# A change to a kernel

A Trainium2 kernel in raw Bass. Each change is traced through the code before it is run; then its result is given, and at the end why.

## The inputs

From the reference program:

~~~python
D_MODEL = 1024
BATCH = 1
SEQ = 256
DEPTH = 1
N_META = 16
CHUNK = 128
META_PAD = (-N_META) % CHUNK
RET_HEADS = 8
RET_DK = 64
RET_DV = 128
RET_QK_W = RET_HEADS * RET_DK
RET_V_W = RET_HEADS * RET_DV
MLA_HEADS = 8
MLA_Q_RANK = 384
MLA_KV_RANK = 256
MLA_NOPE = 64
MLA_ROPE = 32
MLA_DV = 64
MLA_QK = MLA_NOPE + MLA_ROPE
D_FF = ((-(-8 * D_MODEL // 3) + 255) // 256) * 256
ROPE_BASE = 10000.0
RMS_EPS = 1e-6
GN_EPS = 1e-5
SPLIT_SIZES = (RET_QK_W, RET_QK_W, RET_V_W, RET_V_W, MLA_Q_RANK, MLA_KV_RANK, MLA_ROPE, D_MODEL, D_MODEL)
SPLIT_IDX = tuple(int(s) for s in np.cumsum(SPLIT_SIZES)[:-1])
D_IN = int(sum(SPLIT_SIZES))
DEPTH_2 = 2
N_EVEN = (DEPTH_2 + 1) // 2
N_ODD = DEPTH_2 // 2
MIX_W = D_MODEL
A_WIDTH = MIX_W // 2
A_GROUPS = 8
A_GDIM = A_WIDTH // A_GROUPS
B_WIDTH = MIX_W // 2
B_HEADS = 8
B_HDIM = B_WIDTH // B_HEADS
QBLOCK = 128
C_HEADS = 4
C_V = MIX_W // C_HEADS
C_QK = C_V // 2
C_CHUNK = 128
CONV_W = 4
D_FF_2 = 4 * D_MODEL
EPS = 1e-6
def setup_inputs(seed=0):
    out = dict(first_inputs(seed))
    for name, value in second_inputs(seed + 1).items():
        if name != "x":
            out[name + "_2"] = value
    return out
def setup_inputs(seed=0):
    import zlib
    import numpy as np
    out = dict(_drawn_inputs(seed))
    spreads = {}
    factors = {'norm_mix_w': 2.985,
     'ret_gn_w': 6.405,
     'mla_q_norm_w': 8.0,
     'mla_kv_norm_w': 8.0,
     'norm_ffn_w': 3.245,
     'sg_ln_g_2': 3.972,
     'sg_ln_b_2': 8.0,
     'sb_q_norm_g_2': 5.48,
     'sb_k_norm_g_2': 5.459,
     'od_conv_b_2': 8.0,
     'od_i_b_2': 64.0,
     'od_out_norm_g_2': 3.643}
    for name, (base, spread) in spreads.items():
        noise = np.random.default_rng([zlib.crc32(name.encode()), seed]).standard_normal(out[name].shape)
        drawn = base * np.exp(spread * noise) if base else spread * noise
        out[name] = jnp.asarray(drawn.astype(out[name].dtype))
    for name, factor in factors.items():
        out[name] = (out[name] * factor).astype(out[name].dtype)
    return out
~~~

## The kernel

This version passes the check below. Parts that the changes do not touch are left out, as marked.

~~~python
from contextlib import ExitStack
import concourse.bass as bass
from concourse import mybir
F32 = mybir.dt.float32
F32R = mybir.dt.float32r
ALU = mybir.AluOpType
ACT = mybir.ActivationFunctionType
AX_X = mybir.AxisListType.X
P = 128
D = 1024
KT = D // P
S = 256
META = 16
L = S + META
# ... lines 15 to 24 left out
LINE = 2 * S
REACH = S + P
COPIES = 32
# ... lines 28 to 30 left out
for _name, _w in (("ident", 128), ("ones", 128), ("pick2", 34), ("neg_tri", 128), ("neg_ones", 1),
                  ("rot_ret", 128), ("rot_mla", 128), ("cos_ret", L), ("sin_ret", L), ("cos_mla", L),
                  ("sin_mla", L), ("centre", 128), ("pick1", 33)):
    CONST_COLS[_name] = (_at, _w)
    _at += _w
N_CONST = _at
# ... lines 37 to 43 stand in the diff
PAR_COLS = {}
# ... lines 45 to 51 stand in the diff
REGION = {"f1": 3136, "f2": 2176, "f3": 2112, "f4": 2112, "f5": 2048, "f6": 2304}
class Lane:
    def __init__(self, engine, sems, step):
        self.engine, self.sems, self.step = engine, sems, step
# ... lines 56 to 59 left out
    def post(self, ins, name):
        ins.then_inc(self.sems[name], 1)
        self.here[name] = self.here.get(name, 0) + 1
        self.engine.wait_ge(self.sems[name], self.value(name))
    def run(self, ins):
        self.post(ins, self.step)
# ... lines 66 to 86 left out
def plan_chunks(w):
    chunks, index = [], {}
    def add(name, *parts):
        index[name] = len(chunks)
        chunks.append(parts)
    def cols(ap, c0, width, kt=KT):
        v = ap.rearrange("(k p) n -> p k n", p=P)
        return (lambda m: v[:, :, c0:c0 + width]), kt, width
# ... lines 95 to 113 left out
    def hidden_stream(tag, n, up, down):
        for k in range(n):
            add(f"{tag}A{k}", *up(k))
            if k >= 1:
                add(f"{tag}B{k - 1}", *down(k - 1))
        add(f"{tag}B{n - 1}", *down(n - 1))
    def up_cols(ap, width):
        v = ap.rearrange("(k p) n -> p k n", p=P)
        return lambda k: ((lambda c: v[:, :, bass.ds(c * width, width)]), KT, width, k)
    def down_rows(ap, kt):
        v = ap.rearrange("(b k p) n -> b p k n", p=P, k=kt)
        return lambda k: ((lambda c: v[bass.ds(c, 1)].rearrange("b p k n -> (b p) k n")), kt, D, k)
    gate, upp = up_cols(w["w_ffn_gate"][0], 128), up_cols(w["w_ffn_up"][0], 128)
    half = w["w_ffn_down"][0]
    ffn_down = down_rows(half, 1)
    hidden_stream("ffn", D_FF // P, lambda k: (gate(k), upp(k)), lambda k: (ffn_down(k),))
# ... lines 130 to 132 left out
    for j in (2, 3, 0, 1):
        add(f"za{j}", cols(ev, 256 * j, 256))
    stripe("sv", ev, 2048, 2)
    stripe("eo", w["ev_w_out_2"][0], 0, 4)
# ... lines 137 to 145 stand in the diff
    n1, n2 = up_cols(w["mlp_w1_2"][1], 256), down_rows(w["mlp_w2_2"][1], 2)
    hidden_stream("m1", D_MLP // 256, lambda k: (n1(k),), lambda k: (n2(k),))
    return chunks, index
def build(nc, w, params, consts, late, ln_gb, out):
    chunks, index = plan_chunks(w)
# ... lines 151 to 157 left out
    with ExitStack() as ctx:
        def sb(name, shape, dt=F32):
            return ctx.enter_context(nc.sbuf_tensor(name, shape, dt))
        sems = Sems(lambda name: ctx.enter_context(nc.semaphore(name)))
# ... lines 162 to 164 left out
        x_all = sb("x_all", [P, KT, L])
        x2 = x_all[:, :, META:L]
        u = sb("u", [P, 2, KT, L], F32R)
# ... lines 168 to 170 left out
        par = sb("par", [P, N_PAR])
        r_all = sb("r_all", [P, 3, L])
        kr = sb("kr", [P, L])
        small = sb("small", [P, 72])
        reg = {k: sb(k, [P, n]) for k, n in REGION.items()}
        proj = ctx.enter_context(nc.psum_tensor("proj", [P, 4, 512], F32))
        aux = ctx.enter_context(nc.psum_tensor("aux", [P, 4, 512], F32))
        def C(name):
            a, n = CONST_COLS[name]
            return cst[:, a:a + n]
        def V(name, j=0):
            a, _ = PAR_COLS[name]
            return par[:, a + j:a + j + 1]
        late_at = CONST_COLS["rot_ret"][0]
        def LC(name):
            a, n = LATE_COLS[name]
            return cst[:, late_at + a:late_at + a + n]
        def f(name, a, *dims):
            n = 1
            for d in dims:
                n *= d
            ap = reg[name][:, a:a + n]
            if len(dims) == 1:
                return ap
            if len(dims) == 2:
                return ap.rearrange("p (a b) -> p a b", a=dims[0])
            return ap.rearrange("p (a b c) -> p a b c", a=dims[0], b=dims[1])
        def W(part, n, off, kt, cols):
            t = (whi, wlo)[part]
            return t[:, n % RING, off:off + kt * cols].rearrange("p (k n) -> p k n", k=kt)
# ... lines 201 to 206 stand in the diff
        def by_head(ap):
            heads = ap.rearrange("p (k h c) -> p k h c", k=3, h=4)
            return [heads[:, :, :, 0:64], heads[:, :, :, 64:96]]
        def bc(ap, n):
            return ap[:, None, :].to_broadcast([ap.shape[0], n, ap.shape[1]])
        eps, gn_eps, one = small[:, 0:1], small[:, 1:2], small[:, 2:3]
        lg_meta, lg_fwd, lg_bwd = small[:, 4:6], small[0:8, 6:7], small[0:8, 7:8]
        mx, nb = [[small[:, a + 2 * e:a + 2 * e + 2] for e in range(2)] for a in (20, 24)]
        low_tok, rq_tok, neg_rq = small[:, 58:61], small[:, 28:30], small[:, 61:63]
# ... lines 216 to 224 stand in the diff
        gains_and_eps, eps_sq = small[:, 8:16], small[:, 3:4]
        x_tok = f("f1", 0, 3, D)
        warm = f("f3", 0, P)
        sq = f("f2", 0, KT, L)
# ... lines 229 to 231 left out
        rv_tok, rv_meta = f("f1", 0, 2, D), f("f1", 2 * D, 2, P)
# ... lines 233 to 235 left out
        line, gamma = f("f6", 0, LINE)[0:8], f("f6", LINE, LINE)[0:8]
        rel_meta = f("f5", 0, S)
        sd = f("f6", 0, 2, 2, S)
        sd_meta = f("f6", 4 * S, 2, S)
        rows16 = f("f6", 2048, S)
        d_sq = f("f2", 0, 8, S)
        free = cst[:, N_CONST:N_CONST + N_FREE]
        dec_pairs = [f("f6", 6 * S, 2, REACH), free.rearrange("p (a t) -> p a t", a=2), f("f1", 2304, 2, REACH)]
# ... lines 244 to 266 left out
        gamma_rows = nc.dram_tensor("gamma_rows", [HEADS, COPIES, LINE], F32).ap()
        block = ctx.enter_context(nc.Block())
        FFN = dict(tag="ffn", n=D_FF // P, kt=1, k0=0)
# ... lines 270 to 272 left out
        loop_last = [index[f"{d['tag']}B{d['n'] - 1}"] for d in (FFN, M0, M1)]
# ... lines 274 to 279 left out
        turns_of_banks = []
        for n in range(len(chunks)):
            if n not in in_loop and n not in kept_by_scalar:
                turns_of_banks.append(n)
                turns_of_banks += shared_turns.get(n, [])
        order = {n: j for j, n in enumerate(turns_of_banks)}
        bank_turn = {tag: (order[g - 1] + 1) % 2 for tag, g in loop_first.items()}
        def ckv_split(a, k):
            flat = v_all[:, a, 3:8, :].rearrange("p k t -> p (k t)")
            return flat[:, k * L:(k + 1) * L]
        @block.sync
        def _(sp):
            def load(n, i=None):
# ... lines 293 to 295 left out
                for part in chunks[n]:
# ... lines 297 to 299 left out
                    for rows in ((0, P),) if n != in_halves else ((0, P // 2), (P // 2, P)):
                        rows = slice(*rows)
                        sp.dma_start(dst[rows], src(c)[rows]).then_inc(sems[f"raw_landed{n % RING}"], 16)
                    off += kt * width
            x, meta = w["x"][0], w["meta_tokens"]
            first = chunks[0][0][0](None)
            for half, x_sem, w_sem in ((0, "x_left", "first_left"), (1, "x_right", "raw_landed0")):
# ... lines 307 to 311 left out
                sp.dma_start(raw[:, 0, 1024 * half:1024 * half + 1024].rearrange("p (k n) -> p k n", k=4),
                             first[:, 4 * half:4 * half + 4]).then_inc(sems[w_sem], 16)
# ... lines 314 to 329 left out
            for d, tag in ((FFN, "ffn"), (M0, "m0"), (M1, "m1")):
# ... lines 331 to 338 left out
                if tag == "ffn":
                    sp.wait_ge(sems["merged"], 1)
                    sp.dma_start(f("f6", 0, 8, P), w["sg_w_2"][0].rearrange("g t s -> t g s")).then_inc(sems["sg_in"], 16)
                    sp.dma_start(f("f6", 1024, 2, 512), ln_gb).then_inc(sems["sg_in"], 16)
# ... lines 343 to 348 left out
        def _(pe):
            mm = nc.tensor.matmul
            def split_mm(o, w_of, x_of, kt, first=True, last=True, skip=False, gate=None):
                ins = None
                for k in range(kt):
                    if gate:
                        gate(k)
                    for j, (a, b) in enumerate(((0, 0), (0, 1), (1, 0))):
                        ins = mm(o, w_of(a, k), x_of(b, k), start=first and k == 0 and j == 0,
                                 stop=last and k == kt - 1 and j == 2, skip_group_check=skip)
                return ins
# ... lines 360 to 366 left out
            def read_out(name):
                pe.wait_ge(sems["proj_free"], order[index.get(name, name)] + 1)
            def begin(n):
                if not isinstance(n, str):
                    pe.wait_ge(sems["lo_ready"], n + 1)
                m = order[n]
                if m >= 2:
                    pe.wait_ge(sems["proj_free"], m - 1)
                return m, 2 * (m % 2)
            def finish(ins):
                ins.then_inc(sems["chunk_used"], 1)
            def by_pair(norm_no, **sums):
                def gate(k):
                    if k % 2 == 0:
                        if norm_no and k:
                            square_pair(k // 2 - 1, norm_no, **sums)
                        if norm_no and k == 6:
                            square_pair(3, norm_no, **sums)
                        pe.wait_ge(sems["u_ready"], 4 * norm_no + k // 2 + 1)
                return gate
            def project(name, blocks=2, src=u, t0=0, t=L, kt=KT, width=256, m=P, step=P, off=0, gate=None, between=None):
                n = index[name]
                _, b = begin(n)
                for j in range(blocks):
                    ins = split_mm(proj[0:m, b + j, 0:t],
                                   lambda a, k: W(a, n, off, kt, width)[:, k, j * step:j * step + m],
                                   lambda a, k: src[:, a, k, t0:t0 + t], kt, gate=gate if j == 0 else None)
                    if between and j == 0:
                        between()
                finish(ins)
            def project_tokens(name, width=256, gate=None):
                n = index[name]
                _, b = begin(n)
                for j in range(2):
                    ins = split_mm(proj[:, b + j, 0:width],
                                   lambda a, k: u[:, a, k, META + j * P:META + (j + 1) * P],
                                   lambda a, k: W(a, n, 0, KT, width)[:, k, :], KT, gate=gate if j == 0 else None)
                finish(ins)
            def square_pair(c, norm_no, tokens=S, second=False):
                pe.wait_ge(sems["sq_ready"], 4 * norm_no + c + 1)
                for k in (2 * c, 2 * c + 1):
                    weights = gains_and_eps[:, k:k + 1].to_broadcast([P, P]) if second else C("ones")
                    ins = mm(aux[:, 0, 0:tokens], weights, sq_of(tokens)[:, k, :], start=k == 0, stop=k == KT - 1,
# ... lines 410 to 412 left out
            def square_half(c, norm_no):
                pe.wait_ge(sems["sq_ready"], 4 * norm_no + 2 * c + 2)
                for k in range(4 * c, 4 * c + 4):
                    part = slice(32 * (k % 4), 32 * (k % 4) + 32)
                    ins = mm(aux[part, 0, 0:S], C("ones")[:, 0:32], sq_of(S)[:, k, :], start=c == 0, stop=c == 1, skip_group_check=True)
# ... lines 418 to 424 stand in the diff
                    if k in (4, 6):
                        square_half(k // 2 - 2, norm_no)
                    if k % 2 == 0:
                        pe.wait_ge(sems["u_ready"], 4 * norm_no + k // 2 + 1)
                return gate
            def first_sums():
                for k in range(KT):
                    ins = mm(aux[:, 1, 0:S], C("ones"), sq_of(S)[:, k, :], start=k == 0, stop=k == KT - 1)
                ins.then_inc(sems["first_sums"], 1)
            def turn_norm(norm_no):
                pe.wait_ge(sems["rms_ready"], norm_no + 1)
                for b in range(2):
                    ins = mm(aux[:, 0, b:b + 1], r_all[0:1, 0, b * P:(b + 1) * P], C("ones")[0:1, 0:1], start=True, stop=True)
                ins.then_inc(sems["r_turned"], 1)
            def sq_of(tokens):
                return sq if tokens == L else f("f2", 0, KT, S)
# ... lines 441 to 444 left out
            for k in range(KT):
# ... lines 446 to 450 left out
                    ins = nc.tensor.transpose(turned(k)[:, t:t + m], x_tok[0:m, b, k * P:(k + 1) * P], C("ident")[0:m, 0:m])
                ins.then_inc(sems["x_turned"], 1)
            pe.wait_ge(sems["first_left_lo"], 1)
            for k0 in (0, 4):
                if k0:
                    pe.wait_ge(sems["lo_ready"], 1)
                for j in range(2):
                    for k in range(k0, k0 + 4, 2):
                        if j == 0:
                            pe.wait_ge(sems["u_ready"], k // 2 + 1)
# ... lines 461 to 463 left out
            pe.wait_ge(sems["x_ready"], KT)
# ... lines 465 to 468 left out
            ins.then_inc(sems["sum_parts"], 1)
            def token_sums(k):
                if k == 4:
                    pe.wait_ge(sems["parts_kept"], 1)
# ... lines 473 to 620 left out
                        ins = nc.tensor.transpose(o, prob[:, h % 2, b, t:t + m], C("ident"))
# ... lines 622 to 636 left out
            def half_chunk(name, j):
                n = index[name]
                tokens, t0 = (u, META) if name[0] == "g" else (v, 0)
                if j == 0:
                    pe.wait_ge(sems["lo_ready"], n + 1)
                    pe.wait_ge(sems["proj_free"], max(order[n] - 1, order["uk2"] + 1))
# ... lines 643 to 651 left out
            def spread_pair(i):
                m, _ = begin(f"sp{i}")
                for e in range(2):
                    h = 2 * i + e
                    row = 32 * (h % 4) + h // 4
                    pick = spread_r[:, row:row + 1].to_broadcast([P, P])
# ... lines 658 to 674 left out
            for a in range(4):
                first, second = f"gr{2 * a}" if a < 2 else f"ro{2 * a - 4}", f"gr{2 * a + 1}" if a < 2 else f"ro{2 * a - 3}"
# ... lines 677 to 723 left out
            def hidden_layer(d, norm_no):
# ... lines 725 to 774 left out
                pe.wait_ge(sems["proj_free"], order[g - 1])
                up(g, 0, gate=by_half(norm_no), between=lambda: whole_sum(norm_no))
                pe.wait_ge(sems["proj_free"], order[g - 1] + 1)
                up(g + 1, 1)
                pe.wait_ge(sems["rms_ready"], norm_no + 1)
# ... lines 780 to 801 left out
                ins = nc.tensor.transpose(aux[:, 2 + g // 4, (g % 4) * P:(g % 4 + 1) * P], f("f6", 0, 8, P)[:, g, :], C("ident"))
# ... lines 803 to 820 left out
            sb_q, sb_k, sb_v = f("f3", 0, 4, S), f("f3", 1024, 4, S), f("f5", 0, 2, 512)
# ... lines 822 to 879 left out
            begin("yb")
# ... lines 881 to 885 left out
            b = begin(n)[1]
            for k0 in (0, 4):
                for j in range(2):
                    for k in range(k0, k0 + 4, 2):
                        if j == 0 and k == 0:
                            read_out("ya_turn")
                        if j == 0 and k == 4:
                            pe.wait_ge(sems["yb_ready"], 1)
                        if j == 0 and k == 6:
                            read_out("yb")
                        ins = split_mm(proj[:, b + j, 0:S], lambda a, q: W(a, n, 0, KT, 256)[:, k + q, j * P:(j + 1) * P],
                                       lambda a, q: v[:, a, k + q, :], 2, first=k == 0, last=k == 6, skip=True)
            finish(ins)
            for c in range(1, 4):
# ... lines 900 to 913 stand in the diff
            for b in range(2):
                ins = nc.tensor.transpose(aux[:, 0, b * P:(b + 1) * P], rows[:, 0, b * P:(b + 1) * P], C("ident"))
            ins.then_inc(sems["a_turned"], 1)
            project_tokens("ov1")
            pe.wait_ge(sems["a_cols_ready"], 1)
            for j in range(2):
                for h in range(4):
                    head = slice(32 * h, 32 * h + 32)
                    ins = mm(aux[:, h, j * S:(j + 1) * S], LC("pick_head")[head], rows[head, 1 + j, :], start=True, stop=True)
            ins.then_inc(sems["o_spread"], 1)
            project("qk1", t0=META, t=S)
            oqk = f("f3", 0, 8, S)
            ov = f("f5", 0, 2, D)
# ... lines 927 to 982 left out
        def _(eng):
# ... lines 984 to 989 left out
                    eng.wait_ge(sems["chunk_used"], at(lambda m: m - RING + 1, n, i))
# ... lines 991 to 997 left out
            def pump(n):
                while done[0] <= min(n + AHEAD, len(chunks) - 1):
                    split(done[0])
                    done[0] += 1
            def root(src, dst, scale, eps_ap, name):
                A.post(act(dst, src, ACT.Sqrt, bias=eps_ap, scale=scale), name)
            def table_for(func):
                A.run(act(small[:, 17:18], one, func))
            def read_out(name):
                eng.wait_ge(sems["proj_free"], order[index.get(name, name)] + 1)
            nc.scalar.dma_start(cst[:, 0:2 * P], consts[:, 0:2 * P]).then_inc(sems["ident_in"], 16)
            nc.scalar.dma_start(par[:, :], params).then_inc(sems["par_in"], 16)
# ... lines 1010 to 1029 left out
            eng.wait_ge(sems["sum_parts"], 1)
# ... lines 1031 to 1033 left out
            def load_decays(a):
                for q in range(0, P, COPIES):
                    rows = bass.AP(gamma_rows.tensor, 2 * a * COPIES * LINE + P - 1 - q, [[LINE - 1, COPIES], [COPIES * LINE, 2], [1, REACH]])
                    nc.scalar.dma_start(dec_pairs[a % 3][q:q + COPIES], rows).then_inc(sems[f"dec_landed{a}"], 16)
# ... lines 1038 to 1086 left out
            def gate(j):
# ... lines 1088 to 1101 left out
                eng.wait_ge(sems["chunk_used"], index["uv"] + 1)
# ... lines 1103 to 1109 left out
                eng.wait_ge(sems["chunk_used"], index["gr3"] + 1)
# ... lines 1111 to 1114 left out
                eng.wait_ge(sems["chunk_used"], n + 1)
# ... lines 1116 to 1135 left out
            eng.wait_ge(sems["chunk_used"], index["uv"] + 1)
# ... lines 1137 to 1141 left out
            for a in range(4):
                first, second = index["gr0"] + 2 * a, index["gr0"] + 2 * a + 1
# ... lines 1144 to 1164 left out
            for j in range(4):
                eng.wait_ge(sems["merged"], j + 1)
                A.post(act(v[:, 0, 2 * j:2 * j + 2, :], yr[:, 2 * j:2 * j + 2], ACT.Copy, scale=0.5), "merged_hi")
# ... lines 1168 to 1170 left out
            def norm(source, gain, norm_no, eps_ap=eps):
                for c in range(4):
                    if isinstance(source, str):
                        if c == 3:
                            table_for(ACT.Sqrt)
                        pump(index[f"{source}{min(c + 1, 3)}"])
                        read_out(f"{source}{c}")
                    else:
                        eng.wait_ge(sems["x_new"], 4 * source + c + 1)
                    pair = x2[:, 2 * c:2 * c + 2, :]
                    for k in (2 * c, 2 * c + 1):
                        A.post(act(u[:, 0, k, META:L], x2[:, k, :], ACT.Copy, scale=gain(k)), "u_hi")
# ... lines 1183 to 1194 stand in the diff
                g = loop_first[tag]
                def step(n, k, i=None):
                    if i is not None:
# ... lines 1198 to 1205 left out
                        eng.wait_ge(sems["chunk_used"], at(lambda m: m + 1, n, i))
# ... lines 1207 to 1209 left out
                            eng.wait_ge(sems["chunk_used"], at(lambda m: m, g + 2 * k - 1, i))
                    if tag == "ffn":
                        eng.wait_ge(sems["ffn_gate_scaled"], kk(1))
                        A.post(act(proj[:, 2 * ((k + bank_turn[tag]) % 2), 0:S], f("f1", 0, S), ACT.Tanh, scale=0.5), "ffn_gate_tanh")
# ... lines 1214 to 1280 left out
            table_for(ACT.Gelu_apprx_tanh)
            read_out("za1")
            A.post(act(za[:, :, 0:512], za[:, :, 0:512], ACT.Gelu_apprx_tanh), "gelu_ready")
            table_for(ACT.Exp)
# ... lines 1285 to 1288 left out
            table_for(ACT.Exp)
# ... lines 1290 to 1296 left out
                eng.wait_ge(sems["sb_out"], a + 1)
                bank = proj[:, 2 * (order["yb"] % 2) + a, :].rearrange("p (b t) -> p b t", b=2)
                A.post(act(v[:, 0, 4 + 2 * a:6 + 2 * a, :], bank, ACT.Copy), "y_even_hi")
# ... lines 1300 to 1314 stand in the diff
                eng.wait_ge(sems["conv_ready"], j + 1)
                pair = slice(2 * QK_ORDER[j], 2 * QK_ORDER[j] + 2)
                A.post(act(th[:, pair, :], conv_out[:, pair, :], ACT.Tanh, scale=0.5), "conv_tanh")
            def conv_first(j):
                c = QK_ORDER[j]
                read_out(f"qk{c}")
                for k in (2 * c, 2 * c + 1):
                    A.post(act(conv_out[:, k, :], f("f1", 0, 8, S + 3)[:, k, 0:S], ACT.Identity, bias=V("conv_b", k), scale=V("conv_w", k)),
                           "conv_first")
            def weight_exps():
                eng.wait_ge(sems["o_spread"], 1)
                for h in range(4):
                    w = f("f6", 384 * h, 384)
                    A.run(act(w[:, 0:S], aux[:, h, 0:S], ACT.Relu, bias=neg_a[:, h:h + 1]))
# ... lines 1329 to 1335 stand in the diff
            pump(index["qk2"])
            conv_tanh(0)
# ... lines 1338 to 1346 left out
            def o_squares(h):
                eng.wait_ge(sems["o_num"], h + 1)
                for k in (2 * h, 2 * h + 1):
                    A.run(act(f("f1", 0, 8, S)[:, k, :], aux[:, 3, (k % 2) * S:(k % 2 + 1) * S], ACT.Copy, scale=V("on", k)))
# ... lines 1351 to 1354 left out
            def o_gate(h):
                read_out(f"og{h}")
# ... lines 1357 to 1400 left out
        def _(eng):
# ... lines 1402 to 1405 left out
            def tt(o, a, b, op):
                return ve.tensor_tensor(o, a, b, op)
            def stt(o, a, s, b, op0, op1):
                return ve.scalar_tensor_tensor(out=o, in0=a, scalar=s, in1=b, op0=op0, op1=op1)
            def ts(o, a, s, op, s2=None, op2=None):
                return ve.tensor_scalar(o, a, s, s2, op) if op2 is None else ve.tensor_scalar(o, a, s, s2, op, op2)
# ... lines 1412 to 1421 left out
            def pump(n):
                while done[0] <= min(n + AHEAD, len(chunks) - 1):
                    split(done[0])
                    done[0] += 1
            def arrive(name, urgent=False):
                n = index[name]
                if not urgent:
                    pump(n)
                eng.wait_ge(sems["chunk_used"], n + 1)
                return 2 * (order[n] % 2)
            def freed(ins):
                B.post(ins, "proj_free")
# ... lines 1434 to 1449 left out
            def lo_pair(c, gain, norm_no, x=x2, t0=META):
                for k in (2 * c, 2 * c + 1):
                    eng.wait_ge(sems["u_hi"], 8 * norm_no + k + 1)
# ... lines 1453 to 1581 left out
                    eng.wait_ge(sems["chunk_used"], index["uk"] + 1)
# ... lines 1583 to 1650 left out
            B.run(ve.tensor_copy(spread_r, C("ident")))
# ... lines 1652 to 1654 left out
            for a in range(4):
                first, second = index["gr0"] + 2 * a, index["gr0"] + 2 * a + 1
# ... lines 1657 to 1688 left out
                    eng.wait_ge(sems["chunk_used"], n + 1)
# ... lines 1690 to 1729 left out
            rms, half_rms = r_all[:, 0, 0:S], r_all[:, 1, 0:S]
            def token_factors(no):
                eng.wait_ge(sems["r_turned"], no)
                B.post(ve.tensor_copy(r_tok, aux[:, 0, 0:2]), "r_tok_ready")
            def norm_scale(norm_no):
                eng.wait_ge(sems["root_ready"], norm_no + 3)
                B.post(ve.reciprocal(rms, rms), "rms_ready")
            def hidden_layer(d, no, gain=None, norm_no=None):
# ... lines 1738 to 1747 left out
                    eng.wait_ge(sems["chunk_used"], at(lambda m: m + 1, n, i))
# ... lines 1749 to 1781 left out
                for c in range(4 if gain else 0):
                    if c < 3:
                        eng.wait_ge(sems["down_bank"], 3 * no + c + 1)
                    else:
                        eng.wait_ge(sems["chunk_used"], g + 2 * n_h)
                    pair = x2[:, 2 * c:2 * c + 2, :]
                    B.post(tt(pair, pair, auxh[:, 2 * c:2 * c + 2, :], ALU.add), "x_new")
                    if gain and c:
# ... lines 1790 to 1796 stand in the diff
            rf = r_all[:, 1, 0:S]
            norm_scale(2)
            pre = (f("f1", 0, 4, S), f("f1", 1024, 4, S))
            fin = (f("f3", 0, 4, S), f("f3", 1024, 4, S))
            B.run(ts(qg8, V("sb_q"), 0.125, ALU.mult))
            def qk_raw(j, c, urgent=False):
                b = arrive(f"{'sq' if j == 0 else 'sk'}{c}", urgent=urgent)
                freed(tt(pre[j][:, 2 * c:2 * c + 2, :], proj[:, b:b + 2, 0:S], bc(rms, 2), ALU.mult))
            def final_scale(k0, k1):
                for k in range(k0, k1):
                    B.run(stt(x2[:, k, :], x2[:, k, :], V("final", k), rf, ALU.mult, ALU.mult))
            qk_raw(0, 0, urgent=True)
            eng.wait_ge(sems["late_in"], 16)
            B.run(ve.reduce_sum(small[:, 54:58], C("ident").rearrange("p (g c) -> p c g", g=4)[:, 0:4], AX_X))
            B.run(ve.tensor_copy(f("f5", 0, 4, 64), small[:, 54:58][:, :, None].to_broadcast([P, 4, 64])))
            B.run(ve.tensor_copy(ident_r, C("ident")))
            B.run(ts(mask_r, LC("mask_strict")[:, 0:P], 1.0, ALU.subtract, MASKED, ALU.mult))
# ... lines 1814 to 1872 left out
            for g in range(8):
                c = slice(g * 64, (g + 1) * 64)
                m = proj[:, pb + g // 4, (g % 4) * P:(g % 4 + 1) * P].rearrange("p (b c) -> p b c", b=2)
                ins = stt(vg[:, :, c], m, V("sg_b", g), za[:, :, c], ALU.add, ALU.mult)
                if g < 7:
                    B.run(ins)
            freed(ins)
            sb_soft(2)
            sb_soft(3)
            value_part(1, urgent=True)
            eng.wait_ge(sems["y_even_hi"], 1)
            pb = 2 * (order["ya_turn"] % 2)
            freed(tt(v[:, 1, 0:4, :], proj[:, pb:pb + 2, :].rearrange("p a (b t) -> p (a b) t", b=2), hi32(v[:, 0, 0:4, :]), ALU.subtract))
            for a in range(2):
                eng.wait_ge(sems["y_even_hi"], a + 2)
                bank = proj[:, 2 * (order["yb"] % 2) + a, :].rearrange("p (b t) -> p b t", b=2)
                pair = slice(4 + 2 * a, 6 + 2 * a)
                B.post(tt(v[:, 1, pair, :], bank, hi32(v[:, 0, pair, :]), ALU.subtract), "proj_free" if a else "yb_ready")
# ... lines 1891 to 1924 stand in the diff
                for k in (2 * c, 2 * c + 1):
                    o = conv_out[:, k, :]
                    eng.wait_ge(sems["conv_first"], 2 * QK_ORDER.index(c) + k % 2 + 1)
                    for q in range(1, 4):
                        if q > 1:
                            B.run(ins)
                        ins = stt(o, conv_in[:, k, q:q + S], V("conv_w", 8 * q + k), o, ALU.mult, ALU.add)
# ... lines 1932 to 1934 left out
            def conv_silu(c):
                t = conv_out[:, 2 * c:2 * c + 2, :]
                eng.wait_ge(sems["conv_tanh"], QK_ORDER.index(c) + 1)
                B.post(stt(t, f("f2", 0, 8, S)[:, 2 * c:2 * c + 2, :], 1.0, t, ALU.add, ALU.mult), "conv_done")
            ov, osd_of = f("f5", 0, 2, D), lambda h: f("f6", 1536 + 384 * (h % 2), 384)
            ow = lambda h: f("f6", 384 * h, 384)
            oh, og = f("f1", 0, 8, S), f("f4", 0, 8, S)
            dmax, mean = r_all[:, 1, 0:S], r_all[:, 2, 0:S]
            def v_part(c):
                per_token(f"ov{c}", lambda j: ov[:, j, c * 256:(c + 1) * 256], urgent=True)
# ... lines 1945 to 1952 left out
            def o_denominator(h):
                eng.wait_ge(sems["o_den"], h + 1)
                B.run(stt(dmax, aux[:, 2, 0:S], -1.0, f("f1", 2072, 4, S)[:, h, :], ALU.mult, ALU.max))
                B.run(tt(dmax, aux[:, 2, 0:S], dmax, ALU.max))
                B.post(stt(dmax, dmax, EPS, dmax, ALU.mult, ALU.mult), "o_max")
            def o_mean(h):
                eng.wait_ge(sems["o_sum"], h + 1)
                B.post(stt(mean, aux[:, h % 2, 0:S], 1.0 / 256, dmax, ALU.mult, ALU.add), "o_mean")
            def o_norm(h):
# ... lines 1962 to 1964 left out
                B.run(tt(t, t, bc(mean, 2), ALU.mult))
            def y_value(h):
                t = oh[:, 2 * h:2 * h + 2, :]
                eng.wait_ge(sems["gate_tanh"], 13 + h)
                B.post(stt(t, og[:, 2 * h:2 * h + 2, :], 1.0, t, ALU.add, ALU.mult), "y_odd_val")
            def y_lo(h):
                eng.wait_ge(sems["y_odd_hi"], h + 1)
                pair = slice(2 * h, 2 * h + 2)
                B.post(stt(v[:, 1, pair, :], oh[:, pair, :], 0.5, hi32(v[:, 0, pair, :]), ALU.mult, ALU.subtract), "y_odd_ready")
            def weight_mask():
                eng.wait_ge(sems["ow_exp"], 1)
# ... lines 1976 to 1982 stand in the diff
            qk_part(2)
            eng.wait_ge(sems["a_turned"], 1)
            B.post(ts(neg_a, aux[:, 0, 0:S:32], -1.0, ALU.mult), "a_cols_ready")
            conv_silu(0)
            pump(index["qk2"])
            v_part(1)
# ... lines 1989 to 1994 left out
            v_part(2)
# ... lines 1996 to 2003 left out
            v_part(3)
# ... lines 2005 to 2041 left out
            eng.wait_ge(sems["chunk_used"], len(chunks))
            B.post(ve.tensor_copy(f("f4", 1536, 512), aux[:, 3, :]), "right_ready")
def host_constants():
    import numpy as np
    def rope(half, rows):
        inv = np.float32(10000.0) ** (-np.arange(half, dtype=np.float32) / np.float32(half))
        ang = np.arange(L, dtype=np.float32)[None, :] * inv[rows % half][:, None]
        return np.cos(ang), np.sin(ang)
    def rotation(size, starts, half):
        m = np.zeros((P, size), np.float32)
# ... lines 2052 to 2056 left out
    p = np.arange(P)
    one = np.ones((P, P), np.float32)
    cr, sr = rope(32, p)
    cos_m, sin_m = rope(16, p)
    pair = (p[:, None] // 64 + 2 == np.arange(34)[None, :]).astype(np.float32)
    rel_meta = np.maximum(META + np.arange(S)[None, :] - p[:, None] % 32, 0).astype(np.float32)
    line = np.broadcast_to(np.arange(LINE, dtype=np.float32)[None, :] + 1 - S, (P, LINE))
    parts = {"ident": np.eye(P), "ones": one, "pick2": pair, "neg_tri": -np.tril(one), "neg_ones": -one[:, 0:1],
             "rot_ret": rotation(P, (0, 64), 32), "rot_mla": rotation(P, (0, 32, 64, 96), 16), "cos_ret": cr, "sin_ret": sr,
             "cos_mla": cos_m, "sin_mla": sin_m, "centre": np.eye(P) - one / P, "pick1": np.repeat(np.arange(33)[None] == 1, P, 0)}
# ... lines 2067 to 2073 stand in the diff
    import numpy as np
    def col(x):
        return np.reshape(x, (-1, P)).T
    def rows(x):
        return np.broadcast_to(np.reshape(x, (1, -1)), (P, np.size(x)))
# ... lines 2079 to 2091 stand in the diff
_WHOLE = ["x", "meta_tokens", "w_in", "w_ret_out", "w_uq", "w_uk", "w_uv", "w_mla_out", "w_o", "w_ffn_gate", "w_ffn_up",
          "w_ffn_down", "mlp_w1_2", "mlp_w2_2", "ev_w_in_2", "ev_w_out_2", "sg_w_2", "od_w_in_2", "od_w_out_2"]
def kernel(**inputs):
# ... lines 2095 to 2101 left out
    def give(name, a):
        a = _np.ascontiguousarray(a)
        arrays[f"in_{name}_dram"] = a
        return nc.dram_tensor(f"in_{name}_dram", a.shape, _mybir.dt.from_np(a.dtype), kind="ExternalInput").ap()
# ... lines 2106 to 2110 left out
    out = nc.dram_tensor("out_0_dram", (1, S, D), _mybir.dt.float32, kind="ExternalOutput").ap()
# ... lines 2112 to 2114 left out
~~~

## The check

Each version is built for the chip and then run in the instruction-level simulator with its race detector on. The run must end, and the outputs must be finite and agree with the reference within bounds. A version can fail by a data race, a semaphore race, a deadlock, NaN or inf, wrong values, a read of memory that it has not written, or a refusal by the build. The simulator fills memory that was never written with NaN and refuses most reads of bytes that still belong to an earlier tile.

## Change 1, to the kernel above

~~~diff
--- before.py
+++ after.py
@@ -37,7 +37,7 @@
 N_FREE = 3 * S
 LATE_COLS = {}
 _at = 0
-for _name, _w in (("mask_strict", 384), ("mask_causal", 384), ("pick_head", 128)):
+for _name, _w in (("mask_strict", 384), ("mask_causal", 384), ("pick_head", 128), ("pick_gate", 256)):
     LATE_COLS[_name] = (_at, _w)
     _at += _w
 N_LATE = _at
@@ -45,7 +45,7 @@
 _at = 0
 for _name, _w in (("norm_mix", 8), ("gn", 8), ("q_norm", 3), ("kv_norm", 2), ("ffn", 8), ("final", 8),
                   ("mix2", 16), ("mlp2", 16), ("conv_w", 32), ("conv_b", 8), ("on", 8), ("sb_q", 1),
-                  ("sb_k", 1), ("sg_b", 8), ("decay_meta", 2), ("decay_line", 2), ("i_b", 4), ("f_b", 4)):
+                  ("sb_k", 1), ("sg_b", 8), ("decay_meta", 2), ("decay_line", 2), ("i_b", 1), ("f_b", 1)):
     PAR_COLS[_name] = (_at, _w)
     _at += _w
 N_PAR = _at
@@ -137,9 +137,10 @@
     m1, m2 = up_cols(w["mlp_w1_2"][0], 256), down_rows(w["mlp_w2_2"][0], 2)
     hidden_stream("m0", D_MLP // 256, lambda k: (m1(k),), lambda k: (m2(k),))
     od = w["od_w_in_2"][0]
-    add("gates", cols(od, 3072, 8))
     for j, c in enumerate(QK_ORDER):
         add(f"qk{c}", cols(od, 256 * c, 256))
+        if j == 0:
+            add("gates", cols(od, 3072, 8))
         add(f"ov{j}", cols(od, 1024 + 256 * j, 256))
     stripe("og", od, 2048, 4)
     stripe("oo", w["od_w_out_2"][0], 0, 4)
@@ -201,6 +202,8 @@
         def turned(k):
             return proj[:, k - 2, 0:L] if k in (4, 5) else aux[:, k % 6, 0:L]
         query_chunks = (index["uq0"], index["uq1"])
+        def parts_of(norm_no):
+            return {1: 2, 3: 3, 4: 4, 5: 5}[norm_no]
         def by_kind(ap):
             flat = ap.rearrange("p (k n) -> p k n", k=3)
             return [flat[:, :, a:a + 4 * c].rearrange("p k (h c) -> p k h c", h=4) for a, c in ((0, 64), (256, 32))]
@@ -216,9 +219,7 @@
         sums, inverse = small[:, 32:48], [small[:, 48 + 4 * e:52 + 4 * e] for e in range(2)]
         r_tok = small[:, 28:30]
         qg8 = small[:, 30:31]
-        gat = small[:, 32:48]
-        gat_wide = f("f6", 512, 4, P)
-        gat_at = f("f6", 512, 2, 2, P)[:, :, :, 0:P:32]
+        gate_parts, gate_raw, gate_log = f("f6", 512, S)[0:8], f("f6", 768, S), f("f6", 0, S)
         stat = small[:, 48:54]
         both_gains = small[:, 64:72]
         neg_a = small[:, 54:62]
@@ -418,7 +419,7 @@
                 if c == 1:
                     ins.then_inc(sems["sum_parts"], 1)
             def whole_sum(norm_no):
-                pe.wait_ge(sems["parts_kept"], norm_no // 2 + 2)
+                pe.wait_ge(sems["parts_kept"], parts_of(norm_no))
                 mm(aux[:, 0, 0:S], C("ones"), r_all[:, 0, 0:S], start=True, stop=True).then_inc(sems["sumsq"], 1)
             def by_half(norm_no):
                 def gate(k):
@@ -900,14 +901,34 @@
                 project(f"eo{c}", src=v, t=S)
             hidden_layer(M0, 3)
             pe.wait_ge(sems["hidden_val"], M1["k0"])
-            project_tokens("gates", 8, gate=by_pair(4))
-            project("qk0", t0=META, t=S, between=lambda: turn_norm(4))
-            project_tokens("ov0")
-            pe.wait_ge(sems["gates_ready"], 1)
+            n = index["qk0"]
+            b = begin(n)[1]
+            for k in range(0, KT, 2):
+                pe.wait_ge(sems["u_ready"], 4 * 4 + k // 2 + 1)
+                for j in range(2):
+                    ins = split_mm(proj[:, b + j, 0:S], lambda a, q: W(a, n, 0, KT, 256)[:, k + q, j * P:(j + 1) * P],
+                                   lambda a, q: u[:, a, k + q, META:L], 2, first=k == 0, last=k == 6, skip=True)
+                if k == 4:
+                    square_half(0, 4)
+            finish(ins)
+            square_half(1, 4)
+            n = index["gates"]
+            b = begin(n)[1]
+            ins = split_mm(proj[0:8, b, 0:S], lambda a, k: W(a, n, 0, KT, 8)[:, k, :], lambda a, k: u[:, a, k, META:L], KT)
+            finish(ins)
+            whole_sum(4)
+            n = index["ov0"]
+            b = begin(n)[1]
             for j in range(2):
-                for b in range(2):
-                    ins = nc.tensor.transpose(aux[:, 1 + j, b * P:(b + 1) * P], gat_wide[:, 2 * b + j, :], C("ident"))
-            ins.then_inc(sems["gates_turned"], 1)
+                ins = split_mm(proj[:, b + j, 0:256], lambda a, k: u[:, a, k, META + j * P:META + (j + 1) * P],
+                               lambda a, k: W(a, n, 0, KT, 256)[:, k, :], KT)
+                if j == 0:
+                    read_out("gates")
+                    for kind in range(2):
+                        pick = mm(aux[:, 1 + kind, 0:S], LC("pick_gate")[0:8, kind * P:(kind + 1) * P], gate_parts, start=True, stop=True)
+                    pick.then_inc(sems["gates_turned"], 1)
+                    turn_norm(4)
+            finish(ins)
             project("qk2", t0=META, t=S)
             rows = f("f6", 1536, 3, S)
             pe.wait_ge(sems["rows_ready"], 1)
@@ -1183,12 +1204,12 @@
                     ins = act(f("f2", 0, KT, S)[:, 2 * c:2 * c + 2, :], pair, ACT.Square)
                     A.post(ins, "sq_ready")
                 if not isinstance(source, str):
-                    pump(loop_last[source] - 1)
-                if isinstance(source, str):
-                    eng.wait_ge(sems["sum_parts"], norm_no // 2 + 2)
+                    pump(loop_last[source] - 1 + source)
+                if norm_no != 2:
+                    eng.wait_ge(sems["sum_parts"], parts_of(norm_no))
                     A.post(act(r_all[:, 0, 0:S], aux[:, 0, 0:S], ACT.Copy), "parts_kept")
                 eng.wait_ge(sems["sumsq"], norm_no + 1)
-                scale = 1.0 / 32 / D if isinstance(source, str) else 1.0 / D
+                scale = 1.0 / 32 / D if norm_no != 2 else 1.0 / D
                 root(aux[:, 0, 0:S], r_all[:, 0, 0:S], scale, eps_ap, "root_ready")
             def hidden_layer(d):
                 tag, n_h, k0 = d["tag"], d["n"], d["k0"]
@@ -1300,15 +1321,13 @@
             norm("eo", lambda k: V("mlp2", k), 3)
             hidden_layer(M0)
             norm(1, lambda k: V("mix2", 8 + k), 4)
+            pump(index["qk0"])
+            table_for(ACT.Exp)
             pump(index["gates"])
-            table_for(ACT.Exp)
-            fg = gat.rearrange("p (b c) -> p b c", b=2)[:, :, 4:8]
-            ftmp = stat[:, 0:6]
-            ab = f("f6", 0, 8)
             eng.wait_ge(sems["gates_raw"], 1)
-            A.run(act(ab.rearrange("p (b c) -> p b c", b=2), fg, ACT.Abs))
-            A.run(act(ab, ab, ACT.Exp, scale=-1.0))
-            A.post(act(ab, ab, ACT.Ln, bias=one), "gates_log")
+            A.run(act(gate_log, gate_raw, ACT.Abs, bias=V("f_b")))
+            A.run(act(gate_log, gate_log, ACT.Exp, scale=-1.0))
+            A.post(act(gate_log, gate_log, ACT.Ln, bias=one), "gates_log")
             conv_out, th = f("f3", 0, 8, S), f("f2", 0, 8, S)
             ow_all, em_all = f("f6", 0, 1536), f("f1", 2072, 4, S)
             def conv_tanh(j):
@@ -1329,7 +1348,6 @@
                     A.run(act(w[:, S:384], aux[:, h, P:S], ACT.Relu, bias=neg_a[:, 4 + h:5 + h]))
                 A.post(act(ow_all, ow_all, ACT.Exp, scale=-1.0), "ow_exp")
                 A.post(act(em_all, aux[:, :, S:2 * S], ACT.Exp, scale=-1.0), "em_ready")
-            pump(index["qk0"])
             pump(index["ov0"])
             table_for(ACT.Tanh)
             conv_first(0)
@@ -1790,7 +1808,7 @@
                         lo_pair(c - 1, gain, norm_no)
                 if gain:
                     lo_pair(3, gain, norm_no)
-                    pump(loop_last[no] - 1)
+                    pump(loop_last[no] - 1 + no)
             add_blocks("wo", lambda k: V("ffn", k), 1)
             norm_scale(1)
             hidden_layer(FFN, 0, lambda k: both_gains[:, k:k + 1], 2)
@@ -1891,34 +1909,29 @@
             add_blocks("eo", lambda k: V("mlp2", k), 3)
             norm_scale(3)
             hidden_layer(M0, 1, lambda k: V("mix2", 8 + k), 4)
-            B.run(ve.memset(f("f6", 512, 512), 0.0))
+            b = arrive("gates", urgent=True)
+            freed(ve.tensor_copy(gate_parts, proj[0:8, b, 0:S]))
             norm_scale(4)
-            pump(index["gates"] - 1)
-            b = arrive("gates", urgent=True)
-            token_factors(2)
-            B.run(ts(gat[:, 0:8], proj[:, b, 0:8], r_tok[:, 0:1], ALU.mult))
-            freed(ts(gat[:, 8:16], proj[:, b + 1, 0:8], r_tok[:, 1:2], ALU.mult))
-            ga = gat.rearrange("p (b c) -> p b c", b=2)
-            ib = PAR_COLS["i_b"][0]
-            B.post(tt(ga, ga, bc(par[:, ib:ib + 8], 2), ALU.add), "gates_raw")
+            pump(index["qk0"] - 1)
             rows, cum, ones_row = f("f6", 1536, 3, S), f("f6", 1280, S), f("f6", 1024, S)
             conv_in, conv_out = f("f1", 0, 8, S + 3), f("f3", 0, 8, S)
             def qk_part(c):
                 b = arrive(f"qk{c}", urgent=True)
                 freed(tt(conv_in[:, 2 * c:2 * c + 2, 3:S + 3], proj[:, b:b + 2, 0:S], bc(rms, 2), ALU.mult))
-            B.run(ve.tensor_copy(gat_at[:, :, 0, :], ga[:, :, 0:4]))
             B.run(ve.memset(ones_row, 1.0))
             B.run(ve.memset(conv_in[:, :, 0:3], 0.0))
-            pump(index["gates"])
-            eng.wait_ge(sems["gates_log"], 1)
-            ab = f("f6", 0, 8).rearrange("p (b c) -> p b c", b=2)
-            B.post(stt(gat_at[:, :, 1, :], ga[:, :, 4:8], 0.0, ab, ALU.min, ALU.subtract), "gates_ready")
             qk_part(0)
+            pump(index["qk0"])
             def row_sums():
                 eng.wait_ge(sems["gates_turned"], 1)
-                B.run(ve.tensor_copy(rows[:, 1, :], aux[:, 2, 0:S]))
+                B.post(tt(gate_raw, aux[:, 2, 0:S], rms, ALU.mult), "gates_raw")
+                B.run(tt(rows[:, 0, :], aux[:, 1, 0:S], rms, ALU.mult))
+                token_factors(2)
+                B.run(ts(gate_raw, gate_raw, V("f_b"), ALU.add, 0.0, ALU.min))
+                eng.wait_ge(sems["gates_log"], 1)
+                B.run(tt(rows[:, 1, :], gate_raw, gate_log, ALU.subtract))
                 B.run(ve.tensor_tensor_scan(cum, ones_row, rows[:, 1, :], 0.0, ALU.mult, ALU.add))
-                B.run(tt(rows[:, 0, :], aux[:, 1, 0:S], cum, ALU.subtract))
+                B.run(stt(rows[:, 0, :], rows[:, 0, :], V("i_b"), cum, ALU.add, ALU.subtract))
                 B.run(ve.tensor_tensor_scan(rows[:, 1, :], rows[:, 0, :], rows[:, 0, :], 0.0, ALU.max, ALU.max))
                 B.post(tt(rows[:, 2, :], cum, rows[:, 1, :], ALU.add), "rows_ready")
             def conv(c):
@@ -1976,7 +1989,7 @@
                 ow4 = f("f6", 0, 4, 3, P)[:, :, 0:3:2, :]
                 B.run(tt(ow4, ow4, LC("mask_causal")[:, None, None, 0:P].to_broadcast([P, 4, 2, P]), ALU.mult))
             row_sums()
-            pump(index["qk0"])
+            pump(index["gates"])
             v_part(0)
             conv(0)
             pump(index["ov0"])
@@ -2067,7 +2080,9 @@
     consts = np.concatenate([np.asarray(parts[k], np.float32) for k in CONST_COLS] + [line, rel_meta], 1)
     t = np.concatenate([np.arange(S), np.arange(P)])[None, :]
     pick = np.repeat((p[:, None] % 32 == 0).astype(np.float32), P, 1)
-    lates = {"mask_strict": p[:, None] < t, "mask_causal": p[:, None] <= t, "pick_head": pick}
+    kind_head = 4 * (np.arange(2 * P)[None, :] // P) + np.arange(2 * P)[None, :] % P // 32
+    gate = (p[:, None] == kind_head) & (np.arange(2 * P)[None, :] % 32 == 0)
+    lates = {"mask_strict": p[:, None] < t, "mask_causal": p[:, None] <= t, "pick_head": pick, "pick_gate": gate}
     late = np.concatenate([np.asarray(lates[k], np.float32) for k in LATE_COLS], 1)
     return np.ascontiguousarray(consts), np.ascontiguousarray(late)
 def packed_vectors(a):
@@ -2079,13 +2094,15 @@
     fwd, bwd = np.ravel(a["ret_decay_fwd"]), np.ravel(a["ret_decay_bwd"])
     decay_line = np.zeros((P, 2), np.float32)
     decay_line[0:HEADS, 0], decay_line[0:HEADS, 1] = fwd, bwd
+    def by_head(x):
+        return np.repeat(np.reshape(x, (4, 1)), 32, 0)
     parts = {"norm_mix": col(a["norm_mix_w"]), "gn": col(a["ret_gn_w"]), "q_norm": col(a["mla_q_norm_w"]),
              "kv_norm": col(a["mla_kv_norm_w"]), "ffn": col(a["norm_ffn_w"]), "final": col(a["norm_final_w"]),
              "mix2": col(a["mix_norm_g_2"]), "mlp2": col(a["mlp_norm_g_2"]), "conv_w": col(a["od_conv_w_2"]),
              "conv_b": col(a["od_conv_b_2"]), "on": col(a["od_out_norm_g_2"]),
              "sb_q": col(np.tile(np.ravel(a["sb_q_norm_g_2"]), 2)), "sb_k": col(np.tile(np.ravel(a["sb_k_norm_g_2"]), 2)),
              "sg_b": col(a["sg_b_2"]), "decay_meta": np.repeat(np.reshape(fwd, (2, 4)), 32, 1).T, "decay_line": decay_line,
-             "i_b": rows(a["od_i_b_2"]), "f_b": rows(a["od_f_b_2"])}
+             "i_b": by_head(a["od_i_b_2"]), "f_b": by_head(a["od_f_b_2"])}
     params = np.ascontiguousarray(np.concatenate([parts[k] for k in PAR_COLS], 1))
     ln_gb = np.ascontiguousarray(np.stack([rows(a["sg_ln_g_2"]), rows(a["sg_ln_b_2"])], 1))
     return params, ln_gb
~~~

### Trace

1. Hunks, in order.
- LATE_COLS gains `pick_gate` (256 columns); `i_b` and `f_b` shrink to one column each.
- The chunk order becomes qk0, gates, ov0 (it was gates, qk0, ov0).
- `parts_of` maps norms 1, 3, 4, 5 to 2, 3, 4, 5.
- New views of f6: `gate_parts` at 512 on 8 rows, `gate_raw` at 768, `gate_log` at 0.
- PE: qk0 first with `square_half`, then gates as an 8-row product, `whole_sum(4)`, ov0 with the pick matmuls and `turn_norm(4)` inside.
- ACT: norm 4 uses partial sums; the gate log works on [P, S]; the pumps move.
- DVE: gates are copied before `norm_scale(4)`; `row_sums` does the gate arithmetic.
- Host: `pick_gate` and `by_head` columns.

2. Late constants. They land from the start of `rot_ret`. Widths from there to the end of CONST_COLS: 128 + 128 + 4·272 + 128 + 33 = 1505. The late total is 384 + 384 + 128 + 256 = 1152, so it fits. In `pick_gate`, row p is 1 at columns with 4·kind + head = p and column % 32 = 0. Row 0 feeds output partition 0 of kind 0, and row 7 feeds output partition 96 of kind 1. `by_head` gives 128 rows, and head h sits at 32h, which agrees.

3. Partial-sum counts. The printed old values were norm 1: 2, norm 3: 3, norm 5: 4, and norm 4 used none. Norm 4 now adds one `sum_parts` and one `parts_kept`, so norm 4 takes 4 and norm 5 takes 5. `square_half` fills four 32-row blocks of aux bank 0, each repeated 32 times, so the `1.0 / 32 / D` scale fits. `whole_sum(4)` writes aux bank 0 only after ACT's `parts_kept` copy has read it. The count is consistent.

4. Can the split weights starve PE? In the passing version DVE pumped only `gates` before `row_sums`, while PE needed ov0 = gates + 2 before it raised `gates_turned`; so AHEAD is at least 2. Now DVE has `pump(index["qk0"])` before `row_sums`, and ov0 = qk0 + 2, which is covered. For `arrive("gates", urgent=True)`, `pump(loop_last[no] - 1 + no)` with no = 1 reaches loop_last + 2, which is gates. ACT's `pump(loop_last[source] - 1 + source)` gives the same. No starvation follows.

5. proj turns. Let M = order[qk0]; then gates = M+1 and ov0 = M+2, since `turns_of_banks` follows chunk order (both gates and qk0 are looked up in `order` by `read_out`). Banks are `2 * (m % 2)`: qk0 and ov0 share one pair, and gates has the other. `proj_free` is M once eo3 is freed.

6. Do the frees still come in that order? DVE now runs:
`b = arrive("gates", urgent=True)`, `freed(ve.tensor_copy(gate_parts, proj[0:8, b, 0:S]))`, `norm_scale(4)`, then later `qk_part(0)`.
The gates free raises `proj_free` from M to M+1 while qk0 (turn M) is still unread. The counter does not name its chunk.

7. What does PE do at M+1? In `begin("ov0")`, m = M+2 and the wait is `proj_free >= m - 1` = M+1. The gates free alone satisfies it. PE then runs the j = 0 matmuls of ov0 into `proj[:, b, 0:256]`, the first bank of qk0's pair. The next wait, `read_out("gates")`, asks for order[gates]+1 = M+2, and so does wait for qk0's free, but it stands after the j = 0 matmuls. Only j = 1 is protected.

8. Is DVE's read of qk0 ordered before those writes by anything else? `qk_part(0)` waits for `chunk_used` of qk0 and for rms: `whole_sum(4)` on PE, sqrt on ACT, reciprocal on DVE. All of these push the read later. PE between `whole_sum(4)` and ov0 waits only for `lo_ready` of ov0 and `proj_free`. ov0's low part may be split by DVE already by the pump at the end of `hidden_layer(M0, ...)`, which reaches as far as `pump(index["qk0"] - 1)`, or in `pump(index["qk0"])`, which follows `qk_part(0)`. Could AHEAD = 2 put it in the latter? Then ov0 = qk0 + 2 is split only after `qk_part(0)` has been posted, and `lo_ready` would order the overwrite behind the read. With AHEAD of 3 or more nothing orders them.

9. So step 7 depends on AHEAD, whose line is left out. If AHEAD is exactly 2, `pump(index["qk0"] - 1)` reaches gates only, and `lo_ready >= index ov0 + 1` comes after the qk0 free, provided DVE is the one that raises `lo_ready`. The `lo_pair` and split bodies are left out too. This fault is possible, not proven.

10. `gate_raw`. DVE in `row_sums`:
`B.post(tt(gate_raw, aux[:, 2, 0:S], rms, ALU.mult), "gates_raw")`, then a write of rows[:, 0], `token_factors(2)`, then `B.run(ts(gate_raw, gate_raw, V("f_b"), ALU.add, 0.0, ALU.min))`, and only then `eng.wait_ge(sems["gates_log"], 1)`.
ACT: `eng.wait_ge(sems["gates_raw"], 1)`, then `act(gate_log, gate_raw, ACT.Abs, bias=V("f_b"))`.
Does anything hold DVE's in-place write until ACT's Abs has read gate_raw? `B.run` waits only for DVE's own step. `token_factors(2)` waits for `r_turned`, raised by PE's `turn_norm(4)`, which waits for `rms_ready` from DVE. Neither depends on the Abs. `gates_log` does, but it is waited for after the write.

11. Both accesses cover f6 columns 768 to 1023 on all 128 partitions. The engines run their own streams and order each other only through semaphores, as the Trainium skill's overview page states. The write-after-read pair is therefore unordered on every schedule, whatever AHEAD is. If the write won, Abs would see min(raw + f_b, 0) + f_b, so values could go wrong too.

12. Remaining places. `gate_parts` is read by PE after `read_out("gates")`, at M+2, behind the DVE copy. The pick matmuls write aux banks 1 and 2, and `turn_norm(4)` writes aux bank 0 after `rms_ready`, once ACT's root has read it. f6 regions 0–255, 512–767, 768–1023, 1024, 1280 and 1536 onward are disjoint. Operand kinds are legal: one PSUM tensor input per DVE instruction, and narrow K = 8 matmuls from partition 0. No deadlock shows: DVE reaches `row_sums` after freeing qk0, PE passes `read_out("gates")`, and ACT has pumped gates before its wait.

13. Weighing. The run seems to build and to progress to the gate stage. Step 10 is an unordered DVE write against an ACT read of `gate_raw`, certain on every schedule; steps 6 to 9 add a possible PSUM overwrite of qk0, also a race. Wrong values would only follow from these. The forecast is a data race reported by the detector.

Verdict before the run: it fails with a data race (chance of passing: 4 in 100).

### Result

The version failed with a data race.

~~~text
PsumBankConflict: PSUM bank conflict (core 0): DVE READ(proj) and the earlier PE WRITE(proj) both use PSUM bank 0, partitions 0-31, and nothing orders them: the earlier instruction is PE instruction #5714 and engine DVE is only synchronized with PE instructions through #5690.
Prior Instruction I-4194 :  PE Matmult out=[dt.float32@proj_set:[[2048, 128], [1, 256]]] in=[dt.float32r@whi_set+3840:[[8192, 128], [1, 256]], dt.float32r@u_set+4096:[[4352, 128], [1, 128]]] start_tensor_calc=False stop_tensor_calc=True tile_size=(128, 128) tile_position=(0, 0) 
Current Instruction I-7755 : DVE TensorTensor wait:S[chunk_used]>=128 out=[dt.float32@f1_set+3:[[3136, 128], [259, 2], [1, 256]]] in=[dt.float32@proj_set:[[2048, 128], [512, 2], [1, 256]], dt.float32@r_all_set:[[816, 128], [0, 2], [1, 256]]] op=AluOpType.mult  update:S[proj_free]++1
~~~

## Trying a fix

Steps 6 to 8 found it: PE #5714 is the last j = 0 matmul of `ov0` in bank 0, ordered behind no DVE read by I-7755, `qk_part(0)`; DVE knows PE through #5690. `read_out("gates")` belongs before the loop. Step 10's `gate_raw` clamp belongs after the `gates_log` wait.

~~~diff
--- before.py
+++ after.py
@@ -920,9 +920,9 @@
             n = index["ov0"]
             b = begin(n)[1]
+            read_out("gates")
             for j in range(2):
                 ins = split_mm(proj[:, b + j, 0:256], lambda a, k: u[:, a, k, META + j * P:META + (j + 1) * P],
                                lambda a, k: W(a, n, 0, KT, 256)[:, k, :], KT)
                 if j == 0:
-                    read_out("gates")
                     for kind in range(2):
                         pick = mm(aux[:, 1 + kind, 0:S], LC("pick_gate")[0:8, kind * P:(kind + 1) * P], gate_parts, start=True, stop=True)
@@ -1928,6 +1928,6 @@
                 B.run(tt(rows[:, 0, :], aux[:, 1, 0:S], rms, ALU.mult))
                 token_factors(2)
+                eng.wait_ge(sems["gates_log"], 1)
                 B.run(ts(gate_raw, gate_raw, V("f_b"), ALU.add, 0.0, ALU.min))
-                eng.wait_ge(sems["gates_log"], 1)
                 B.run(tt(rows[:, 1, :], gate_raw, gate_log, ALU.subtract))
                 B.run(ve.tensor_tensor_scan(cum, ones_row, rows[:, 1, :], 0.0, ALU.mult, ALU.add))
~~~

The wait for M+2 counts both frees, so every `ov0` matmul follows DVE's read of `qk0`. It cannot deadlock: `qk_part(0)` needs only `whole_sum(4)` and earlier work. The clamp now follows ACT's Abs, whose result reaches `gates_log`. ACT's `conv_first(0)` asks only for M+1, but its earlier `gates_raw` wait covers it. The main risk is a race or ring limit in left-out lines that the first fault hid. Chance of passing: 84 in 100.

The patched version passed the check.

The run confirms that the patched version passes, though it was not run on a chip. The earlier wait cures the reported race; the clamp's new place, not tested alone, has no proof from the run. Given up are the overlap of `ov0`'s j = 0 matmuls with the wait for `qk0`'s free and that of the clamp with ACT's gate log. Moving the `gates` copy behind `qk_part(0)` would instead restore turn order.

## Why change 1 failed

The deciding rule comes from the code: `proj_free` is a bare count, and the wait for M+1 in `begin("ov0")` stands for the free of qk0 only if the frees come in `order`. In change 1 the free of gates came first and met that wait while qk0 was still unread. The passing kernel used and freed gates before qk0, in turn order.

A chip could be harmed: the Trainium skill's PSUM page says that a TensorE write meeting a VectorE read on one bank and quadrant at the same time raises `PSUM_COLLISION`, and unread qk0 sums can be overwritten.

The trace in hindsight. The outcome was reached with a different fault ranked first. Step 9 left the reported pair "possible, not proven", because the `AHEAD` line is left out, and step 13 put `gate_raw` ahead of it. The result settles that doubt: `lo_ready` did not order ov0 behind `qk_part(0)`, so `AHEAD` is likely 3 or more.

The `gate_raw` race of steps 10 and 11 follows from the printed code, but no run reported it. The patched version does not have it, since the clamp now stands behind the `gates_log` wait.

To carry over. When a change reorders chunks that share PSUM banks through one counting semaphore, list the consumer's increments in program order beside the assigned turns; a free out of turn can let the next producer in over an unread bank, unless its wait counts every free up to the one it needs, as the patched wait for M+2 does, or something else orders it behind the read.
